# A change to a kernel

A Trainium2 kernel in raw Bass. Each change is traced through the code before it is run; then its result is given, and at the end why.

## The inputs

From the reference program:

~~~python
D_MODEL = 1024
BATCH = 1
SEQ = 1024
DEPTH = 2
DEC_BATCH = 8
DEC_SEQ = 1
PAST_LEN = 2048
PAGE_SIZE = 128
N_EVEN = (DEPTH + 1) // 2
N_ODD = DEPTH // 2
H_A = 4
DK_A = D_MODEL // 8
DV_A = D_MODEL // 8
CONV_A = 4
CHUNK_A = 64
H_B = 8
DH_B = D_MODEL // 16
Q_BLOCK = 128
FORGET_BIAS = 9.0
D_CONV = D_MODEL
CONV_C = 31
N_MEM = 256
H_X = 4
DH_X = D_MODEL // H_X
D_FF = 4 * D_MODEL
EPS = 1e-6
W_QK_A = H_A * DK_A
W_V_A = H_A * DV_A
W_B = H_B * DH_B
W_CONV_A = 2 * W_QK_A + W_V_A
OFF_ZA = W_CONV_A
OFF_AA = OFF_ZA + W_V_A
OFF_BA = OFF_AA + H_A
OFF_QB = OFF_BA + H_A
OFF_KB = OFF_QB + W_B
OFF_VB = OFF_KB + W_B
OFF_FB = OFF_VB + W_B
P_EVEN = OFF_FB + H_B
kernel_name = 'hybrid_gdn_fox_conformer_step'
F32 = jnp.float32
~~~

The reference program's inputs, by name, type and shape:

~~~text
x_prompt: float32 [1, 1024, 1024]
x_sample: float32 [8, 1, 1024]
mem_prompt: float32 [1, 256, 1024]
cache_fox_k: float32 [1, 160, 128, 8, 64]
cache_fox_v: float32 [1, 160, 128, 8, 64]
cache_fox_logf: float32 [1, 160, 128, 8]
page_table: int32 [8, 16]
state_gdn: float32 [1, 8, 4, 128, 128]
state_gdn_conv: float32 [1, 8, 3, 1536]
state_cfm_conv: float32 [1, 8, 30, 1024]
cache_mem_k: float32 [2, 8, 256, 4, 256]
cache_mem_v: float32 [2, 8, 256, 4, 256]
norm_mix: float32 [2, 1024]
w_in_e: float32 [1, 1024, 3600]
conv_a: float32 [1, 4, 1536]
a_log: float32 [1, 4]
dt_bias: float32 [1, 4]
gnorm_a: float32 [1, 128]
b_f: float32 [1, 8]
w_out_e: float32 [1, 1024, 1024]
w_pw1: float32 [1, 1024, 2048]
b_pw1: float32 [1, 2048]
w_dw: float32 [1, 31, 1024]
b_dw: float32 [1, 1024]
ln_g: float32 [1, 1024]
ln_b: float32 [1, 1024]
w_pw2: float32 [1, 1024, 1024]
norm_mem: float32 [2, 1024]
norm_x: float32 [2, 1024]
w_xq: float32 [2, 1024, 1024]
w_xkv: float32 [2, 1024, 2048]
w_xo: float32 [2, 1024, 1024]
norm_f: float32 [2, 1024]
w_up: float32 [2, 1024, 4096]
w_down: float32 [2, 4096, 1024]
norm_out: float32 [1024]
~~~

## The kernel

This version passes the check below. Parts that the changes do not touch are left out, as marked.

~~~python
from contextlib import ExitStack, contextmanager
import concourse.bass as bass
from concourse import mybir
P = 128
D = 1024
KC = D // P
SEQ, NB = 1024, 8
T = SEQ + NB
N3 = T // 3
QT = SEQ // P
PAST, PAGE = 2048, 128
NPG = PAST // PAGE
HA, HB, DHB = 4, 8, 64
HX, DHX, NMEM = 4, 256, 256
CA, CC = 4, 31
EPS = 1e-6
NEG = -1e30
FF_GROUPS = 4
# ... lines 19 to 25 left out
AX = mybir.AxisListType
ds = bass.ds
# ... lines 28 to 30 left out
VOFF, _o = {}, 0
for _n, _w in VECS:
    VOFF[_n] = (_o, _w)
    _o += _w
NVEC = _o
STREAM = [("v_fox", 1), ("k_fox", 1), ("q_fox", 1), ("conv", 3), ("z", 1)]
PAIR0, GROUP0, _p, _g = {}, {}, 0, 0
for _n, _w in STREAM:
    PAIR0[_n], GROUP0[_n] = _p, _g
# ... lines 40 to 55 left out
class Steps:
    def __init__(self, eng, sem):
        self.eng, self.sem, self.n, self.at = eng, sem, 0, None
    def link(self, ins):
        self.n += 1
        ins.then_inc(self.sem, 1)
        self.eng.wait_ge(self.sem, self.n if self.at is None else self.at + self.n)
# ... lines 63 to 67 left out
    def loop(self, trips, per):
        entry = self.n
        with self.eng.Fori(0, trips) as i:
            self.at, self.n = i * per + entry, 0
            yield i
            assert self.n == per, f"{self.n} linked steps in a round, not {per}"
        self.at, self.n = None, entry + trips * per
def build(nc, xT_in, memT_in, vecs_in, x_spill, wall, wallb, wgate_in, st_gconv_in, st_cconv_in, pages_in, kpool, vpool, fpool, st_gdn,
          cmk, cmv, yT, fkT, fv, flf, gdn_p, gconv, gkeep, gdn_s, cconv, ckeep, mkT, mv):
    ctx = ExitStack()
    with ctx:
        def sb(name, shape, dt=F32):
            return ctx.enter_context(nc.sbuf_tensor(name, shape, dt))
        def sem(name):
            return ctx.enter_context(nc.semaphore(name))
# ... lines 83 to 85 left out
        XW = KC * T
        xT = at("xT", 0, [P, KC, T])
        aT = at("aT", XW, [P, KC, T])
        big = at("big", 2 * XW, [P, 12, T])
        hT = at("hT", 2 * XW + 12 * T, [P, KC, T])
        wk = at("wk", 3 * XW + 12 * T, [P, 8850])
# ... lines 92 to 101 left out
        vec = sb("vec", [P, NVEC])
        ident = sb("ident", [P, P])
        ones = sb("ones", [P, P])
# ... lines 105 to 114 left out
        eps = small[:, 48:49]
# ... lines 116 to 118 left out
        ps = ctx.enter_context(nc.psum_tensor("ps", [P, 8, 512], F32))
        def v(name, c=0, n=1):
            return vec[:, VOFF[name][0] + c:VOFF[name][0] + c + n]
        def part(buf, off, *shape):
            n = 1
            for s in shape:
                n *= s
            flat = buf[:, off:off + n]
            if len(shape) == 1:
                return flat
            names = "abcd"[:len(shape)]
            return flat.rearrange(f"p ({' '.join(names)}) -> p {' '.join(names)}",
                                  **{a: s for a, s in zip(names[1:], shape[1:])})
        bigf = big[:, :, :].rearrange("p a b -> p (a b)")
        hTf = hT[:, :, :].rearrange("p a b -> p (a b)")
        aTf = aT[:, :, :].rearrange("p a b -> p (a b)")
        psf = ps[:, :, :].rearrange("p a b -> p (a b)")
        def thirds(ap):
            return ap.rearrange("p (a n) -> p a n", a=3)
        def psum_set(s):
            return ps[:, 3 * s:3 * s + 3, 0:N3]
        in_loaded = sem("in_loaded")
        w_loaded = [sem("w_loaded0"), sem("w_loaded1")]
        consts_ready = sem("consts_ready")
        psum_ready = sem("psum_ready")
        psum_free = sem("psum_free")
        stored = sem("stored")
        act_steps, dve_steps, pool_steps = sem("act_steps"), sem("dve_steps"), sem("pool_steps")
        nm_sq, nm_add, nm_sum, nm_rt, nm_rc, nm_bc, nm_cp, nm_out, nm_t, nm_hi = (sem("nm_" + n) for n in (
            "sq", "add", "sum", "rt", "rc", "bc", "cp", "out", "t", "hi"))
        w_split = sem("w_split")
        n_stored = [0]
        S = {}
        def pool_consts(pool):
# ... lines 153 to 196 left out
            g.memset(ones[:], 1.0).then_inc(consts_ready, 1)
        wgate = part(wk, 8700, KC, 16)
        def sp_loads(sp):
            for dst, src in ((xT[:], xT_in), (vec[:], vecs_in), (wgate, wgate_in),
                             (pages, pages_in), (pagec[:], pages_in.rearrange("a (p b) -> (a p) b", b=1))):
                sp.dma_start(dst, src).then_inc(in_loaded, 16)
            def load(i, s):
                sp.dma_start(w[:, s, :, :], wall[ds(2 * i + s, 1)].rearrange("a p (k n) -> p (a k) n", k=KC))\
                    .then_inc(w_loaded[s], 16)
            for s in range(2):
                load(0, s)
            for s in range(2):
                sp.wait_ge(psum_ready, 9 * (s + 1))
                load(1, s)
            with sp.Fori(2, NPAIRS) as i:
                for s in range(2):
                    sp.wait_ge(psum_ready, i * 4 + (G_V - 8 + 2 * (s + 1)))
# ... lines 214 to 219 left out
            def tiles(t0, t1):
                with sp.Fori(0, (t1 - t0) // 2) as i:
                    for s in range(2):
                        if s == 0:
                            sp.wait_ge(psum_ready, GROUPS_A)
                        sp.wait_ge(w_split, i * 2 + (s + 1 + t0))
                        sp.dma_start(w_raw[:, s, :, :],
                                     wallb[ds(i * 2 + (s + t0), 1)].rearrange("a p (k n) -> p (a k) n", k=KC))\
                            .then_inc(w_loaded[s], 16)
# ... lines 229 to 231 left out
        def split_tile(pool, s, i, t0):
            one = ones[:, :].rearrange("p (a n) -> p a n", a=1).to_broadcast([P, KC, P])
            pool.wait_ge(w_loaded[s], i * 16 + 16 * (NPAIRS + t0 // 2 + 1))
            pool.wait_ge(psum_ready, i * 2 + (GROUPS_A + t0 + s - 1))
# ... lines 236 to 243 left out
        def pool_hand_back(pool, name):
            with pool.Fori(0, 8) as i:
                pool.wait_ge(psum_ready, i + (GROUP0[name] + 1))
                pool.sem_inc(w_split, 1)
        sq, acc0, rbc0 = part(wk, 0, 2, T), part(wk, 2 * T, T), part(wk, 3 * T, T)
# ... lines 249 to 252 left out
        X_NORM, M_NORM, F_NORM = (2, 7), (1, 6), (3, 8)
# ... lines 254 to 286 left out
        def act_norm(act, n, src, width, wait):
# ... lines 288 to 292 left out
        def act_square(act, n, src, width, c):
            if c >= 2:
                act.wait_ge(nm_add, 8 * n + c - 1)
            nc.scalar.activation(bufs(n)[0][:, c % 2, 0:width], src[:, c, :], ACT.Square).then_inc(nm_sq, 1)
# ... lines 297 to 312 left out
        def act_hi(act, n, c):
# ... lines 314 to 316 left out
            nc.scalar.activation(h_hi[:, c, :], tt[:, c % 2], ACT.Copy).then_inc(nm_hi, 1)
        def act_mixed_norms(act, l, name):
# ... lines 319 to 322 left out
            for c in range(KC):
# ... lines 324 to 327 left out
                act.wait_ge(psum_free, GROUP0[name] + c + 1)
                act_square(act, x, xT, T, c)
        def dve_norm(dve, n, width, residual_of=None):
            sq, acc, rbc = bufs(n)
            if residual_of is None:
                for c in range(KC):
                    dve.wait_ge(nm_sq, 8 * n + c + 1)
                    if c == 0:
                        nc.vector.tensor_copy(acc[:, 0:width], sq[:, 0, 0:width]).then_inc(nm_add, 1)
# ... lines 337 to 340 left out
            else:
                g0 = GROUP0[residual_of]
                S["dve"].link(nc.vector.memset(acc, 0.0))
                dve.wait_ge(psum_free, g0)
                with dve.Fori(0, 2) as i:
                    for j in range(4):
                        dve.wait_ge(psum_ready, i * 4 + (g0 + j + 1))
                        nc.vector.tensor_tensor(at_chunk(xT, i * 4 + j), at_chunk(xT, i * 4 + j), psum_set(j % 2), ALU.add)\
                            .then_inc(psum_free, 1)
                        dve.wait_ge(nm_sq, i * 4 + (8 * n + j + 1))
                        dve.wait_ge(nm_add, i * 4 + (8 * n + j))
                        nc.vector.tensor_tensor(acc, acc, sq[:, j % 2], ALU.add).then_inc(nm_add, 1)
# ... lines 353 to 357 left out
        def dve_mixed_norms(dve, l, name):
            m, x, g0 = M_NORM[l], X_NORM[l], GROUP0[name]
            sqm_, accm_, _ = bufs(m)
            sq, acc, _ = bufs(x)
            S["dve"].link(nc.vector.memset(acc, 0.0))
            dve.wait_ge(psum_free, g0)
            for c in range(KC):
                dve.wait_ge(psum_ready, g0 + c + 1)
                nc.vector.tensor_tensor(thirds(xT[:, c, :]), thirds(xT[:, c, :]), psum_set(c % 2), ALU.add)\
                    .then_inc(psum_free, 1)
                if c == 0:
                    for k in range(KC):
# ... lines 370 to 372 left out
                        else:
                            nc.vector.tensor_tensor(accm_, accm_, sqm_[:, k % 2], ALU.add).then_inc(nm_add, 1)
# ... lines 375 to 377 left out
                nc.vector.tensor_tensor(acc, acc, sq[:, c % 2], ALU.add).then_inc(nm_add, 1)
# ... lines 379 to 383 left out
        def dve_scale(dve, n, src, dst, width, gain):
# ... lines 385 to 395 left out
            for c in range(KC):
                if c >= 2:
                    dve.wait_ge(nm_out, OUT0[n] + c - 1)
                nc.vector.scalar_tensor_tensor(out=tt[:, c % 2], in0=src[:, c, :], scalar=v(gain, c), in1=rbc[:, 0:width],
# ... lines 400 to 403 left out
        def pe_product(pe, name, pairs, src, width, wait_src):
            wait_src(pe)
            p0, g0 = PAIR0[name], GROUP0[name]
            cols = [(n * N3, N3) for n in range(3)] if width == T else [(0, width)]
            with pe.Fori(0, pairs) as i:
                for s in range(2):
                    pe.wait_ge(w_loaded[s], i * 16 + 16 * (p0 + 1))
                    for o in range(2):
                        j = 2 * s + o
                        st = (g0 + j) % 2
                        pe.wait_ge(psum_free, i * 4 + (g0 + j - 1))
                        for k in range(KC):
                            for n, (c0, cn) in enumerate(cols):
# ... lines 417 to 422 stand in the diff
                    wait_src(pe, k)
                for n_pass, (wt, src) in enumerate(((w_hi, hi), (w_hi, lo), (w_lo, hi))):
                    for n in range(3):
                        ins = nc.tensor.matmul(ps[:, 3 * (j % 2) + n, 0:N3], wt[:, j % 2, k, :],
                                               src[:, k, n * N3:(n + 1) * N3], start=(k == 0 and n_pass == 0),
                                               stop=(k == KC - 1 and n_pass == 2))
            ins.then_inc(psum_ready, 1)
        def pe_product3(pe, name, rounds, hi, lo, wait_src):
            t0, g0 = TILE0[name], GROUP0[name]
            with pe.Fori(0, rounds) as i:
                for j in range(4):
                    pe.wait_ge(w_split, i * 4 + (t0 + j + 3))
                    pe.wait_ge(psum_free, i * 4 + (g0 + j - 1))
                    product3_tile(pe, j, hi, lo, wait_src if j == 0 else None)
        def pe_product3_mem(pe, name, l, hi, lo, wait_src):
            t0, g0 = TILE0[name], GROUP0[name]
            for j in range(8):
# ... lines 440 to 444 left out
                pe.wait_ge(psum_free, g0 + j - 1)
                product3_tile(pe, j, hi, lo, wait_src if j == 0 else None)
        def epilogue(eng, name, pairs, op):
            g0 = GROUP0[name]
            with eng.Fori(0, pairs) as i:
                for j in range(4):
                    eng.wait_ge(psum_ready, i * 4 + (g0 + j + 1))
                    op(i, j, (g0 + j) % 2).then_inc(psum_free, 1)
        def at_chunk(buf, c):
            return buf[:, ds(c, 1), :].rearrange("p a (b n) -> p (a b) n", b=3)
        def after(*pairs):
            def wait(eng):
                for s, n in pairs:
                    eng.wait_ge(s, n)
            return wait
        def freed(name, pairs):
            return (psum_free, GROUP0[name] + 4 * pairs)
        def store(pool, dst, src):
            n_stored[0] += 1
            pool.dma_start(dst, src).then_inc(stored, 16)
# ... lines 465 to 467 left out
        def pe_values(pe):
            pe.wait_ge(nm_out, 8)
            for s in range(2):
                pe.wait_ge(w_loaded[s], 16)
                for t in range(QT + 1):
                    g = 9 * s + t
                    m = P if t < QT else NB
                    if g >= 2:
                        pe.wait_ge(psum_free, g - 1)
# ... lines 477 to 479 left out
                    ins.then_inc(psum_ready, 1)
        def act_values(act):
            for g in range(18):
                s, t = divmod(g, 9)
                act.wait_ge(psum_ready, g + 1)
# ... lines 485 to 488 left out
                ins.then_inc(psum_free, 1)
        gates_ready, gates_u, gates_exp, gates_done = (sem(n) for n in (
# ... lines 491 to 494 left out
        tile_at = [t * P for t in range(QT)] + [T - P]
# ... lines 496 to 519 left out
        def act_gate_sums(act):
            act.wait_ge(gates_u, 2)
            for src, dst in ((G_GC, G_E), (G_KD, G_KD), (G_EL, G_EL)):
                nc.scalar.activation(gt[:, :, dst, :], gt[:, :, src, :], ACT.Exp).then_inc(gates_exp, 1)
        def dve_gates(dve):
# ... lines 525 to 528 left out
            bias = v("gate_bias", 0, 16).rearrange("p (a n) -> p a n", a=1).to_broadcast([P, 9, 16])
# ... lines 530 to 562 left out
        fox_cst, fox_qk, fox_cb, fox_cbc, fox_s, fox_m, fox_e, fox_pt, fox_ptc, fox_o, fox_on, fox_ot, fox_otc = (
            sem("fox_" + n) for n in ("cst", "qk", "cb", "cbc", "s", "m", "e", "pt", "ptc", "o", "on", "ot", "otc"))
# ... lines 565 to 628 left out
        def act_fox(act):
            act.sem_inc(fox_otc, 1)
            with act.Fori(0, 4) as i:
                for h in range(2):
                    act.wait_ge(fox_cb, i * 2 + (h + 1))
                    nc.scalar.activation(f_neg[:, h, :], psf[:, 0:SEQ], ACT.Copy, scale=-1.0).then_inc(fox_cbc, 1)
# ... lines 635 to 640 left out
                for n in range(NT):
# ... lines 642 to 647 left out
                    nc.scalar.activation(f_pt[:, n % 2, 0:wd], psf[:, 2048:2048 + wd], ACT.Copy).then_inc(fox_ptc, 1)
# ... lines 649 to 651 left out
        def pool_fox(pool):
            pool.wait_ge(*freed("q_fox", 1))
            pool.wait_ge(gates_exp, 6)
            for i in range(4):
# ... lines 656 to 658 left out
                nc.gpsimd.tensor_copy(f_k, kf[:, i, 0:SEQ]).then_inc(fox_qk, 1)
# ... lines 660 to 695 left out
        fs = {n: sem("fs_" + n) for n in fs_names}
# ... lines 697 to 702 left out
        s_sn = part(xTf, 8192, NB, HB)
# ... lines 704 to 710 left out
        s_mx, s_mb, s_sum, s_rs, s_cq = (part(wk, 5764 + 64 * n, NB, HB) for n in range(5))
        s_mc = part(wk, 6100, 1)
        def heads_even_odd(ap, odd):
            return ap.rearrange("p b (c t) -> p t c b", t=2)[:, odd]
        def pool_fox_rows(pool):
            pool.wait_ge(fox_otc, 5)
            for n, src in ((0, qf), (1, kf)):
                dst = (s_q, s_k)[n]
                nc.gpsimd.tensor_copy(dst, src[:, :, SEQ:T]).then_inc(fs["small"], 1)
# ... lines 720 to 723 left out
        def load_pages(eng, src, r, s, done):
            for g in range(4):
                pg = eng.value_load(pages[0:1, ds(r * 8 + (4 * s + g), 1)], min_val=0, max_val=src.shape[0] - 1)
                eng.dma_start(s_ring[:, s, g, :], src[ds(pg, 1)].rearrange("a p n -> p (a n)"))\
                    .then_inc(fs[f"{done}{s}"], 16)
# ... lines 729 to 733 left out
        def pe_fox_rows(pe):
# ... lines 735 to 744 left out
            for c in range(4):
                ins = nc.tensor.transpose(ps[:, 7, c * NB:(c + 1) * NB], vs[:, c * P:(c + 1) * P], ident[0:NB, 0:NB])
# ... lines 747 to 750 left out
            for h in range(HB):
                ins = nc.tensor.transpose(psf[:, 2048 + h * P:2048 + (h + 1) * P],
                                          s_lft.rearrange("p (t h) -> p h t", h=HB)[:, h, :], ident[:])
# ... lines 754 to 756 left out
            for h in range(HB):
                to = psf[:, 2048 + h * P:2048 + (h + 1) * P]
                nc.tensor.matmul(to, later[:], s_lf[:, h, :], start=True, stop=False)
                nc.tensor.matmul(to, s_tot[:, h:h + 1].to_broadcast([P, P]), page_later[:], start=False, stop=True)
            for h in range(HB):
                ins = nc.tensor.matmul(ps[:, 6, h * NB:(h + 1) * NB], lf[:, QT, h:h + 1].to_broadcast([P, P]),
                                       ident[:, P - NB:P], start=True, stop=True)
            ins.then_inc(fs["bias"], 1)
            pe.wait_ge(fs["snp"], 1)
            pe.wait_ge(fs["qbc"], 2)
            for t in range(2):
                ins = nc.tensor.matmul(ps[:, 1 + 2 * t, 0:32], ones[64 * t:64 * t + 64, :], s_qk[64 * t:64 * t + 64, :],
                                       start=True, stop=True)
# ... lines 770 to 784 stand in the diff
        def pool_fox_values(pool, i):
            pool.wait_ge(fs["free"], i * 8 + 34)
            for e in range(2):
                nc.gpsimd.tensor_copy(s_pad[:, e, :, HB * e:HB * e + HB],
                                      s_pr[:, ds(i * 2 + e, 1)].rearrange("p a g h -> p (a g) h")).then_inc(fs["small"], 1)
        def pe_fox_values(pe, i, e, q):
            if (e, q) == (0, 0):
                pe.wait_ge(fs["small"], i * 2 + 4)
            pe.wait_ge(fs[f"vring{q % 2}"], i * 256 + 64 * (2 * e + q // 2 + 1))
            for g in range(4):
# ... lines 795 to 798 left out
        def pe_fox_turn(pe, i):
            pe.wait_ge(fs["pvc"], i * 2 + 1)
            for c in range(4):
                for n in range(2):
                    ins = nc.tensor.matmul(ps[:, 7, c * 2 * HB:(c + 1) * 2 * HB], s_out[:, c * P:(c + 1) * P],
                                           strips[:, n, 0:2 * HB], start=(n == 0), stop=(n == 1))
            ins.then_inc(fs["turned"], 1)
        def act_fox_rows(act):
            act.wait_ge(fs["qb"], 1)
            nc.scalar.activation(s_qb[:, 0:4, :], ps[:, 0:4, :], ACT.Copy).then_inc(fs["qbc"], 1)
            act.wait_ge(fs["lft"], 1)
            nc.scalar.activation(s_lf.rearrange("p h t -> p (h t)"), psf[:, 2048:3072], ACT.Copy).then_inc(fs["lfc"], 1)
            act.wait_ge(fs["qb"], 2)
            nc.scalar.activation(s_qb[:, 4:8, :], ps[:, 0:4, :], ACT.Copy).then_inc(fs["qbc"], 1)
            act.wait_ge(fs["bias"], 1)
            act.wait_ge(fs["lftot"], 1)
            nc.scalar.activation(s_lft, psf[:, 2048:3072], ACT.Copy).then_inc(fs["biasc"], 1)
            nc.scalar.activation(s_cq, ps[:, 6, 0:64].rearrange("p (h b) -> p b h", b=NB), ACT.Copy).then_inc(fs["biasc"], 1)
        def act_fox_soft(act):
            act.wait_ge(fs["by_dve"], 3)
            nc.scalar.activation(s_sc, s_sc, ACT.Exp).then_inc(fs["ex"], 1)
            nc.scalar.activation(s_sn, s_sn, ACT.Exp).then_inc(fs["ex"], 1)
        def act_fox_values(act, i):
            act.wait_ge(fs["free"], i * 8 + 42)
            nc.scalar.activation(s_out, ps[:, 6, :], ACT.Copy).then_inc(fs["pvc"], 1)
# ... lines 824 to 830 left out
        def dve_fox_rows(dve):
# ... lines 832 to 838 left out
            vv.tensor_reduce(s_tot, s_lft.rearrange("p (t h) -> p h t", h=HB), AX.X, ALU.add).then_inc(fs["lftot"], 1)
            dve.wait_ge(fs["sn"], 1)
            for t in range(2):
                ins = vv.tensor_copy(heads_even_odd(s_sn, t), ps[:, 1 + 2 * t, 0:32].rearrange("p (c b) -> p c b", b=NB))
# ... lines 843 to 845 left out
        def dve_key_scores(dve, i, j, link):
            vv = nc.vector
            for s in range(2):
                q = 2 * (j % 2) + s
                dve.wait_ge(fs[f"ring{s}"], i * 256 + 64 * (j + 1))
                dve.wait_ge(fs["free"], i * 8 + (2 * j + s + 2))
                link(vv.tensor_tensor(s_prod.rearrange("p (g n) -> p g n", g=4), s_ring[:, s, :, :],
                                      s_qb[:, ds(i * 2 + j // 2, 1), :].to_broadcast([P, 4, 512]), ALU.mult))
                vv.tensor_reduce(s_sc[:, ds(i * 2 + j // 2, 1), 4 * q:4 * q + 4, :].rearrange("p a g h -> p (a g h)"),
                                 s_prod.rearrange("p (x n) -> p x n", n=DHB), AX.X, ALU.add).then_inc(fs["free"], 1)
        def dve_fox_soft(dve):
            link, vv = S["dve"].link, nc.vector
            dve.wait_ge(fs["free"], 34)
            dve.wait_ge(fs["biasc"], 2)
            link(vv.tensor_tensor(s_sc, s_sc, s_lft.rearrange("p (h b g) -> p b g h", h=HB, b=NB), ALU.add))
            cq = s_cq.rearrange("p b (a h) -> p b a h", a=1).to_broadcast([P, NB, NPG, HB])
# ... lines 862 to 870 stand in the diff
            dve.wait_ge(fs["ex"], 1)
# ... lines 872 to 878 stand in the diff
            vv.tensor_tensor(s_pr, s_sc, rs, ALU.mult).then_inc(fs["by_dve"], 1)
        def dve_fox_out(dve):
            link, vv = S["dve"].link, nc.vector
            dve.wait_ge(fs["pvc"], NB)
            for t in range(2):
                half = slice(64 * t, 64 * t + 64)
# ... lines 885 to 944 stand in the diff
                if h >= 2:
                    act.wait_ge(l2_ps, n0 + h - 1)
                nc.scalar.activation(sq[:, h % 2, :], src[:, h, :], ACT.Square).then_inc(l2_sq, 1)
            act.wait_ge(l2_ps, n0 + heads)
            nc.scalar.activation(l_st[:, 0:9 * heads], ps[:, 6, 0:9 * heads], ACT.Sqrt, bias=eps[:, 0:1], scale=scale)\
# ... lines 950 to 960 stand in the diff
            link(vv.reciprocal(qk_rc, qk_st))
            rc = qk_rc.rearrange("p (k h t) -> p k t h", k=2, t=9)
            link(vv.tensor_scalar(gt[:, :, G_RQ, :], rc[:, 0], float(P) ** -0.5, None, ALU.mult))
            link(vv.tensor_copy(gt[:, :, G_RK, :], rc[:, 1]))
            link(vv.tensor_tensor(gt[:, :, G_RQE, :], gt[:, :, G_RQ, :], gt[:, :, G_E, :], ALU.mult))
            vv.tensor_tensor(gt[:, :, G_RKB, :], gt[:, :, G_RK, :], gt[:, :, G_B, :], ALU.mult).then_inc(l2_rt, 1)
        gd = {n: sem("gd_" + n) for n in ("st", "bc", "n", "p", "dt", "ex", "kt", "vt", "kb", "lt", "l", "lc", "ed",
                                          "b", "x", "xc", "e", "u", "uc", "ws", "vn", "o", "oc", "s")}
        Q8 = 2 * HA * P
        def quad(buf, n):
            return part(buf, n * Q8, 2 * HA, P)
        kn, kb, qn, qg, vS, ktok, vb, kbg = (quad(hTf, n) for n in range(8))
        kd, DT, AT, LT, L_, E_, D_ = (quad(wk, n) for n in range(7))
        X_, B_, u_, wT, vn = DT, (LT, kn), kb, L_, D_
        S_ = part(wk, 7168, HA, P)
        cst = part(wk, 7680, 2, 11, 4)
# ... lines 977 to 979 left out
        def per_token(kind):
            return cst[:, :, kind, :].rearrange("p a (h n) -> p a h n", n=1).to_broadcast([P, 2, HA, P])
        def split(ap):
            return ap.rearrange("p (a h) n -> p a h n", a=2)
        def over8(m):
            return m.rearrange("p (a n) -> p a n", a=1).to_broadcast([P, 2 * HA, P])
        def pool_gdn(pool):
            pool.wait_ge(*freed("z", 1))
            pool.wait_ge(l2_rt, 2)
            pool.wait_ge(fs["by_dve"], 5)
            S["pool"].link(nc.gpsimd.memset(s_pad, 0.0))
            with pool.Fori(0, QT // 2) as i:
                pool.wait_ge(gd["s"], i * 2 + 1)
                pool_fox_values(pool, i)
                nc.gpsimd.tensor_copy(cst, gt[:, ds(i * 2, 2), :, :]).then_inc(gd["st"], 1)
                nc.gpsimd.tensor_copy(split(vS), big[:, 8:12, ds(i * 256, 256)].rearrange("p h (a n) -> p a h n", a=2))\
                    .then_inc(gd["st"], 1)
                pool.wait_ge(gd["kt"], i + 1)
                pool.wait_ge(gd["st"], i * 2 + 2)
# ... lines 999 to 1007 left out
        def pe_gdn(pe):
            mm = nc.tensor.matmul
            def each(op, done, xs=range(2 * HA)):
                for x in xs:
                    ins = op(x)
                ins.then_inc(gd[done], 1)
            with pe.Fori(0, QT // 2) as i:
                pe.wait_ge(gd["st"], i * 2 + 2)
# ... lines 1016 to 1060 left out
        def act_gdn(act):
            act.sem_inc(gd["oc"], 1)
            with act.Fori(0, QT // 2) as i:
                act.wait_ge(gd["p"], i * 4 + 2)
                nc.scalar.activation(ktok, P67, ACT.Copy).then_inc(gd["kt"], 1)
# ... lines 1066 to 1068 left out
                nc.scalar.activation(L_, P01, ACT.Copy).then_inc(gd["lc"], 1)
                for s in range(1, 7):
                    act.wait_ge(gd["x"], i * 6 + s)
                    nc.scalar.activation(X_, P01, ACT.Copy).then_inc(gd["xc"], 1)
# ... lines 1073 to 1077 left out
                nc.scalar.activation(u_, P01, ACT.Copy).then_inc(gd["uc"], 1)
                nc.scalar.activation(wT, P23, ACT.Copy).then_inc(gd["uc"], 1)
# ... lines 1080 to 1083 left out
        def dve_gdn(dve):
            vv = nc.vector
            link = S["dve"].link
            dve.wait_ge(l2_rt, 2)
            vv.memset(S_, 0.0).then_inc(gd["s"], 1)
            with S["dve"].loop(QT // 2, 16) as i:
# ... lines 1090 to 1115 left out
                vv.tensor_tensor(D_, over8(ident[:, :]), D_, ALU.subtract).then_inc(gd["ed"], 1)
# ... lines 1117 to 1134 left out
        gs = {n: sem("gs_" + n) for n in ("st", "cb", "n", "ps", "vn", "vr", "out")}
        NS = HA * NB
        st = part(hTf, 0, NB, HA, P)
# ... lines 1138 to 1141 left out
        def pool_gdn_rows(pool):
            pool.wait_ge(gd["s"], QT + 1)
            store(pool, gdn_p, S_)
            pool.dma_start(st.rearrange("p b h n -> p (b h) n"), st_gdn.rearrange("b h p n -> p (b h) n"))\
                .then_inc(gs["st"], 16)
            pool.wait_ge(fs["out"], 2)
            pool.dma_start(xT[:], xT_in).then_inc(fs["back"], 16)
        def pe_gdn_rows(pe):
# ... lines 1150 to 1156 left out
            pe.wait_ge(gs["st"], 16)
# ... lines 1158 to 1171 left out
        def dve_gdn_rows(dve):
# ... lines 1173 to 1187 left out
            vv.tensor_tensor(cols[:, 8:12], g_qk, pr[:, :, :, 1], ALU.add).then_inc(gs["vn"], 1)
# ... lines 1189 to 1203 left out
        gn = {n: sem("gn_" + n) for n in ("rc", "bc", "u")}
# ... lines 1205 to 1219 left out
        def dve_head_norm(dve):
            link, vv = S["dve"].link, nc.vector
            dve.wait_ge(l2_rt, 3)
# ... lines 1223 to 1263 left out
        def pe_memory(pe, l):
            t0, g0 = TILE0[f"mk{l}"], GROUP0[f"mk{l}"]
# ... lines 1266 to 1384 left out
            nc.tensor.transpose(ps[0:32, 2, 0:P], r_mx.rearrange("p b h -> p (b h)"), ident[:]).then_inc(xa["by_pe"], 1)
# ... lines 1386 to 1458 left out
        def dve_cross(dve, l):
# ... lines 1460 to 1474 left out
            def row(r, e):
# ... lines 1476 to 1498 left out
            vv.tensor_reduce(r_mx, r_sc.rearrange("p b m h -> p b h m"), AX.X, ALU.max).then_inc(xa["by_dve"], 1)
            dve.wait_ge(xa["by_pe"], 3 * l + 1)
            vv.tensor_reduce(r_mc[0:32, :], ps[0:32, 2, 0:P], AX.X, ALU.max).then_inc(xa["by_dve"], 1)
            dve.wait_ge(xa["by_pe"], 3 * l + 2)
# ... lines 1503 to 1505 left out
            vv.tensor_tensor(r_sc, r_sc, over_mem(r_mb), ALU.subtract).then_inc(xa["by_dve"], 1)
            dve.wait_ge(xa["ex"], l + 1)
            vv.tensor_reduce(r_sum, r_sc.rearrange("p b m h -> p b h m"), AX.X, ALU.add).then_inc(xa["by_dve"], 1)
            dve.wait_ge(xa["by_pe"], 3 * l + 3)
# ... lines 1510 to 1514 left out
            ins.then_inc(xa["by_dve"], 1)
# ... lines 1516 to 1520 left out
        ff_sq, ff_hi, ff_lo = sem("ff_sq"), sem("ff_hi"), sem("ff_lo")
        def act_up(act, l, g):
            name = f"up{l}{g}"
            g0 = GROUP0[name]
            n0 = 8 * (FF_GROUPS * l + g)
            act.wait_ge(psum_free, g0)
            if n0 == 0:
                act.sem_inc(ff_lo, 2)
            with act.Fori(0, 2) as i:
                for j in range(4):
                    act.wait_ge(ff_lo, i * 4 + (n0 + j + 1))
                    act.wait_ge(psum_ready, i * 4 + (g0 + j + 1))
                    nc.scalar.activation(thirds(tt[:, j % 2]), psum_set(j % 2), ACT.Relu).then_inc(psum_free, 1)
                    act.wait_ge(ff_sq, i * 4 + (n0 + j + 1))
                    nc.scalar.activation(a_hi[:, ds(i * 4 + j, 1), :].rearrange("p a n -> p (a n)"), tt[:, j % 2], ACT.Copy)\
                        .then_inc(ff_hi, 1)
        def dve_up(dve, l, g):
            g0 = GROUP0[f"up{l}{g}"]
            n0 = 8 * (FF_GROUPS * l + g)
            with dve.Fori(0, 2) as i:
                for j in range(4):
                    dve.wait_ge(psum_free, i * 4 + (g0 + j + 1))
                    nc.vector.tensor_tensor(tt[:, j % 2], tt[:, j % 2], tt[:, j % 2], ALU.mult).then_inc(ff_sq, 1)
                    dve.wait_ge(ff_hi, i * 4 + (n0 + j + 1))
                    chunk = slice(None), ds(i * 4 + j, 1), slice(None)
# ... lines 1546 to 1556 left out
        cm = {n: sem("cm_" + n) for n in ("pad", "st", "glu", "diag", "used", "pv", "out", "sum", "by_pe", "by_act", "xc", "taps", "spill")}
        x4_loaded = [sem(f"x4_loaded{n}") for n in range(8)]
# ... lines 1559 to 1572 left out
        def pool_conformer(pool):
            pool.wait_ge(nm_out, 40)
            nc.gpsimd.memset(glu[:, :, 0:CC - 1], 0.0).then_inc(cm["pad"], 1)
            pool.dma_start(d_st, st_cconv_in).then_inc(cm["st"], 16)
            w0 = VOFF["w_dw"][0] + 4 * CC
            for a in range(4):
                pool.dma_start(d_taps[32 * a:32 * a + 32].rearrange("p g c t -> p g (c t)"),
                               vecs_in[:, w0:w0 + 4 * CC].rearrange("(g p) n -> p g n", g=4)).then_inc(cm["taps"], 16)
        def pool_gates(pool):
            t0 = TILE0["pw1"] + 2
            with S["pool"].loop(4, 4) as i:
                for h in range(2):
                    for s in range(2):
                        split_tile(pool, s, i * 2 + h, t0)
                    pool.wait_ge(psum_free, i * 4 + (GROUP0["pw1"] + 2 * h + 2))
                    x = glu[:, ds(i * 2 + h, 1), CC - 1:].rearrange("p a n -> p (a n)")
                    nc.gpsimd.tensor_tensor(x, x, d_sg[:, h, :], ALU.mult).then_inc(cm["glu"], 1)
        def pe_conv(pe):
            pe.wait_ge(*freed("pw1", 4))
# ... lines 1592 to 1599 left out
        def act_conv_out(act):
            for n in range(8):
                c, half = 4 + n // 2, n % 2
                act.wait_ge(cm["used"], n + 1)
                nc.scalar.activation(glu[:, c, half * 512:half * 512 + 512], ps[:, n, :], ACT.Identity,
                                     bias=v("b_dw", c)).then_inc(cm["pv"], 1)
        def sp_conv(sp):
# ... lines 1607 to 1622 left out
            sp.wait_ge(psum_ready, GROUP0["pw1"] + 16)
# ... lines 1624 to 1627 left out
        def act_pw1(act):
            g0 = GROUP0["pw1"]
            b0 = VOFF["b_pw1"][0]
            act.wait_ge(psum_free, g0)
            act.wait_ge(cm["pad"], 1)
            act.wait_ge(nm_out, 40)
            with act.Fori(0, 4) as i:
                for j in range(4):
                    act.wait_ge(psum_ready, i * 4 + (g0 + j + 1))
                    h = j // 2
                    if j % 2 == 0:
                        nc.scalar.activation(thirds(glu[:, ds(i * 2 + h, 1), CC - 1:].rearrange("p a n -> p (a n)")),
                                             psum_set(0), ACT.Identity, bias=vec[:, ds(i * 2 + (b0 + h), 1)])\
                            .then_inc(psum_free, 1)
                    else:
                        act.wait_ge(cm["glu"], i * 2 + (h + 1))
                        nc.scalar.activation(thirds(d_sg[:, h, :]), psum_set(1), ACT.Sigmoid,
                                             bias=vec[:, ds(i * 2 + (b0 + 8 + h), 1)]).then_inc(psum_free, 1)
        def dve_conformer(dve):
            vv, g0 = nc.vector, GROUP0["pw1"]
            w0, bd = VOFF["w_dw"][0], VOFF["b_dw"][0]
            dve.sem_inc(cm["glu"], 2)
            link = S["dve"].link
            dve.wait_ge(cm["taps"], 64)
# ... lines 1652 to 1662 left out
            dve.wait_ge(cm["st"], 16)
# ... lines 1664 to 1719 left out
        def pe_mean(pe):
# ... lines 1721 to 1725 left out
            ins.then_inc(cm["by_pe"], 1)
# ... lines 1727 to 1730 left out
            ins.then_inc(cm["by_pe"], 1)
        def act_mean(act):
            act.wait_ge(cm["by_pe"], 1)
            nc.scalar.activation(sm[:, 0:9], ps[:, 6, 0:9], ACT.Copy, scale=1.0 / D).then_inc(cm["by_act"], 1)
            act.wait_ge(cm["by_pe"], 2)
            nc.scalar.activation(rbc1, psf[:, 0:T], ACT.Copy).then_inc(cm["by_act"], 1)
        copy_to = lambda dst, scale=1.0: (lambda i, j, st: nc.scalar.activation(at_chunk(dst, i * 4 + j), psum_set(st),
                                                                             ACT.Copy, scale=scale))
        def act_memory(act, l):
            g0, x = GROUP0[f"mk{l}"], X_NORM[l]
            act.wait_ge(psum_free, g0)
            for t in range(16):
                act.wait_ge(psum_ready, g0 + t + 1)
                if t < 8:
                    ins = nc.scalar.activation(m_k[:, t, :], ps[:, 3 * (t % 2), 0:NMEM], ACT.Copy)
                else:
                    ins = nc.scalar.activation(m_v[:, :, (t - 8) * P:(t - 7) * P],
                                               ps[:, 3 * (t % 2), 0:256].rearrange("p (m n) -> p m n", m=2), ACT.Copy)
                ins.then_inc(psum_free, 1)
# ... lines 1750 to 1759 left out
        @block.gpsimd
        def _(pool):
            S["pool"] = Steps(pool, pool_steps)
            pool_consts(pool)
            pool_fox(pool)
            store(pool, fkT.rearrange("(c p) t -> p c t", p=P), kf)
            store(pool, fv[0:SEQ, :].rearrange("(t p) n -> p t n", p=P), vf)
            store(pool, fv[SEQ:T, :], vs)
            store(pool, flf[0:SEQ, :].rearrange("(t p) n -> p t n", p=P), lf[:, 0:QT, :])
            store(pool, flf[SEQ:T, :], lf[P - NB:P, QT, :])
# ... lines 1770 to 1776 stand in the diff
            pool_gdn(pool)
            pool_gdn_rows(pool)
            pool.wait_ge(gs["out"], 1)
            store(pool, gdn_s, st.rearrange("p b h n -> p (b h) n"))
            pool.wait_ge(gn["u"], 4)
            pool.wait_ge(stored, 16 * n_stored[0])
            pool.sem_inc(mix_free, 1)
            pool_split(pool, 0, 2)
            pool.wait_ge(cat_lo, 8)
            pool_cross(pool, 0)
# ... lines 1787 to 1801 left out
        def _(act):
            S["act"] = Steps(act, act_steps)
            act.wait_ge(consts_ready, 1)
            def once(*pairs):
                return lambda eng, c: after(*pairs)(eng) if c == 0 else None
            def behind(name):
                return lambda eng, c: eng.wait_ge(psum_free, GROUP0[name] + c + 1)
            act_norm(act, 0, xT, T, once((in_loaded, 80)))
            act_values(act)
            act_gates(act)
            epilogue(act, "k_fox", 1, copy_to(kf))
            act_gate_sums(act)
            epilogue(act, "q_fox", 1, copy_to(qf, float(DHB) ** -0.5))
# ... lines 1815 to 1823 stand in the diff
            act_squares(act, big[:, 8:12, :], HA, 1.0 / P, sq, l_st)
            act_cat(act)
            def cross(l):
                act_mixed_norms(act, l, ("out", "pw2")[l])
                act_memory(act, l)
                epilogue(act, f"xq{l}", 2, copy_to(q32, float(DHX) ** -0.5))
                act_cross(act, l)
            def mlp(l):
                act_norm(act, F_NORM[l], xT, T, behind(f"xo{l}"))
                act_scale(act, F_NORM[l])
# ... lines 1834 to 1886 left out
            mlp(1)
            dve_scale(dve, 9, xT, y_out, T, "norm_out")
        @block.tensor
        def _(pe):
            pe.wait_ge(consts_ready, 1)
            pe_norm(pe, 0, T)
            pe_values(pe)
            pe_gates(pe)
            pe_product(pe, "k_fox", 1, hT, T, after())
            pe_gate_sums(pe)
# ... lines 1897 to 1906 stand in the diff
            pe_product3_mem(pe, "out", 0, h_hi, h_lo, by_chunk(cat_lo, 0))
            def cross(l):
                pe.wait_ge(nm_out, OUT0[M_NORM[l]] + 8)
                pe_memory(pe, l)
                pe_product3(pe, f"xq{l}", 2, h_hi, h_lo, by_chunk(nm_out, OUT0[X_NORM[l]]))
                pe_cross(pe, l)
                pe_product3(pe, f"xo{l}", 2, h_hi, h_lo, at_once((xa["oc"], 8 * l + 10), (xa["pvc"], 2 * l + 2)))
                pe_norm(pe, F_NORM[l], T)
            cross(0)
# ... lines 1916 to 2003 left out
~~~

## The check

Each version is built for the chip and then run in the instruction-level simulator with its race detector on. The run must end, and the outputs must be finite and agree with the reference within bounds. A version can fail by a data race, a semaphore race, a deadlock, NaN or inf, wrong values, a read of memory that it has not written, or a refusal by the build. The simulator fills memory that was never written with NaN and refuses most reads of bytes that still belong to an earlier tile. The race detector takes semaphore waits and drains, with what follows from them, as order. Queue order serves between TensorE's matmuls and transposes, except in the row-tile case below; on another engine it does not order a compute instruction's write after an earlier compute instruction's read, whatever the distance. It also counts as data races, when nothing orders them, two engines on one PSUM bank and 32-partition quadrant, reads included; two matmuls from different row tiles of one tiling mode into one bank and quadrant; and two Pool instructions in which different Q7 cores both read or both write the same 16 partitions, the cores being counted from each operand's start partition. A wait on an engine's compute instruction covers its earlier compute instructions. Most reads of SBUF or PSUM bytes last written under another tensor's name are refused, padding included.

## Change 1, to the kernel above

~~~diff
--- before.py
+++ after.py
@@ -417,6 +417,23 @@
                                 ins = nc.tensor.matmul(ps[:, 3 * st + n, 0:cn], w[:, s, k, o * P:(o + 1) * P],
                                                        src[:, k, c0:c0 + cn], start=(k == 0), stop=(k == KC - 1))
                         ins.then_inc(psum_ready, 1)
+        def pe_product_with(pe, name, i, src, between):
+            p0, g0 = PAIR0[name], GROUP0[name]
+            for s in range(2):
+                pe.wait_ge(w_loaded[s], 16 * (p0 + i + 1))
+                for o in range(2):
+                    j = 2 * s + o
+                    st = (g0 + j) % 2
+                    pe.wait_ge(psum_free, 4 * i + g0 + j - 1)
+                    for k in range(KC):
+                        for n in range(3):
+                            ins = nc.tensor.matmul(ps[:, 3 * st + n, 0:N3], w[:, s, k, o * P:(o + 1) * P],
+                                                   src[:, k, n * N3:(n + 1) * N3], start=(k == 0), stop=(k == KC - 1))
+                        if (j, k) in between and k < KC - 1:
+                            between[j, k](pe)
+                    ins.then_inc(psum_ready, 1)
+                    if (j, KC - 1) in between:
+                        between[j, KC - 1](pe)
         def product3_tile(pe, j, hi, lo, wait_src=None):
             for k in range(KC):
                 if wait_src is not None:
@@ -770,15 +787,16 @@
             ins.then_inc(fs["sn"], 1)
             pe.wait_ge(fs["biasc"], 2)
             pe.wait_ge(fs["snc"], 1)
-        def pe_fox_soft(pe):
-            pe.wait_ge(*freed("z", 1))
+        def pe_key_max(pe):
             pe.wait_ge(fs["by_dve"], 1)
-            nc.tensor.transpose(ps[0:64, 2, 0:P], s_mx.rearrange("p b h -> p (b h)"), ident[:]).then_inc(fs["by_pe"], 1)
+            nc.tensor.transpose(ps[0:64, 7, 0:P], s_mx.rearrange("p b h -> p (b h)"), ident[:]).then_inc(fs["by_pe"], 1)
+        def pe_key_shift(pe):
             pe.wait_ge(fs["by_dve"], 2)
-            nc.tensor.matmul(ps[:, 3, 0:64], s_mc[0:64, :].to_broadcast([64, P]), ident[0:64, 0:64], start=True, stop=True)\
+            nc.tensor.matmul(ps[:, 7, 128:192], s_mc[0:64, :].to_broadcast([64, P]), ident[0:64, 0:64], start=True, stop=True)\
                 .then_inc(fs["by_pe"], 1)
+        def pe_key_sum(pe):
             pe.wait_ge(fs["by_dve"], 4)
-            nc.tensor.matmul(ps[:, 2, 128:192], ones[:], s_sum.rearrange("p b h -> p (b h)"), start=True, stop=True)\
+            nc.tensor.matmul(ps[:, 7, 192:256], ones[:], s_sum.rearrange("p b h -> p (b h)"), start=True, stop=True)\
                 .then_inc(fs["by_pe"], 1)
         s_pad = part(xTf, 6144, 2, NPG, 32)
         s_out = part(xTf, 5248, 512)
@@ -862,9 +880,9 @@
             link(vv.tensor_tensor(s_sc, s_sc, cq, ALU.add))
             vv.tensor_reduce(s_mx, s_sc.rearrange("p b g h -> p b h g"), AX.X, ALU.max).then_inc(fs["by_dve"], 1)
             dve.wait_ge(fs["by_pe"], 1)
-            vv.tensor_reduce(s_mc[0:64, :], ps[0:64, 2, 0:P], AX.X, ALU.max).then_inc(fs["by_dve"], 1)
+            vv.tensor_reduce(s_mc[0:64, :], ps[0:64, 7, 0:P], AX.X, ALU.max).then_inc(fs["by_dve"], 1)
             dve.wait_ge(fs["by_pe"], 2)
-            link(vv.tensor_tensor(s_mb, ps[:, 3, 0:64].rearrange("p (b h) -> p b h", h=HB), s_sn, ALU.max))
+            link(vv.tensor_tensor(s_mb, ps[:, 7, 128:192].rearrange("p (b h) -> p b h", h=HB), s_sn, ALU.max))
             mb = s_mb.rearrange("p b (a h) -> p b a h", a=1).to_broadcast([P, NB, NPG, HB])
             link(vv.tensor_tensor(s_sn, s_sn, s_mb, ALU.subtract))
             vv.tensor_tensor(s_sc, s_sc, mb, ALU.subtract).then_inc(fs["by_dve"], 1)
@@ -872,7 +890,7 @@
             vv.tensor_reduce(s_sum, s_sc.rearrange("p b g h -> p b h g"), AX.X, ALU.add).then_inc(fs["by_dve"], 1)
             dve.wait_ge(fs["ex"], 2)
             dve.wait_ge(fs["by_pe"], 3)
-            link(vv.tensor_tensor(s_rs, ps[:, 2, 128:192].rearrange("p (b h) -> p b h", h=HB), s_sn, ALU.add))
+            link(vv.tensor_tensor(s_rs, ps[:, 7, 192:256].rearrange("p (b h) -> p b h", h=HB), s_sn, ALU.add))
             link(vv.reciprocal(s_rs, s_rs))
             link(vv.tensor_tensor(s_sn, s_sn, s_rs, ALU.mult))
             rs = s_rs.rearrange("p b (a h) -> p b a h", a=1).to_broadcast([P, NB, NPG, HB])
@@ -885,60 +903,91 @@
                 link(vv.tensor_tensor(s_pv[half], s_v[half], heads_even_odd(s_sn, t)[half], ALU.mult))
                 vv.tensor_tensor(aT[half, 4:8, SEQ:T], s_pv[half], s_o.rearrange("p b (c t) -> p t c b", t=2)[half, t],
                                  ALU.add).then_inc(fs["out"], 1)
-        conv_done, conv_st, conv_pad, conv_silu = (sem("conv_" + n) for n in ("done", "st", "pad", "silu"))
+        conv_done, conv_st, conv_pad, conv_silu, conv_tap = (sem("conv_" + n) for n in ("done", "st", "pad", "silu", "tap"))
         c_raw = part(wk, 6400, T + 3)
         c_tail = part(wk, 7800, 12, 3 + NB)
         c_st = part(wk, 7932, 12, 3, NB)
+        c_row = part(wk, 8220, 4, NB)
         def pool_conv(pool):
             pool.wait_ge(stored, 16 * 5)
             pool.wait_ge(fs["turned"], 1)
             nc.gpsimd.memset(c_raw[:, 0:3], 0.0).then_inc(conv_pad, 1)
             pool.dma_start(c_st, st_gconv_in).then_inc(conv_st, 16)
         def act_conv(act):
-            g0 = GROUP0["conv"]
+            g0, w0 = GROUP0["conv"], VOFF["conv_a"][0]
             act.wait_ge(conv_pad, 1)
-            with act.Fori(0, 3) as i:
-                for j in range(4):
-                    st = (g0 + j) % 2
-                    act.wait_ge(psum_ready, i * 4 + (g0 + j + 1))
-                    nc.scalar.activation(c_tail[:, ds(i * 4 + j, 1), :].rearrange("p a n -> p (a n)"),
-                                         ps[:, 3 * st + 2, N3 - NB - 3:N3], ACT.Copy)
-                    nc.scalar.activation(thirds(c_raw[:, 3:T + 3]), psum_set(st), ACT.Copy).then_inc(psum_free, 1)
-                    act.wait_ge(conv_done, i * 4 + (j + 1))
-                    chunk = big[:, ds(i * 4 + j, 1), :].rearrange("p a n -> p (a n)")
-                    nc.scalar.activation(chunk, chunk, ACT.Silu).then_inc(conv_silu, 1)
+            for c in range(12):
+                st = (g0 + c) % 2
+                act.wait_ge(psum_ready, g0 + c + 1)
+                nc.scalar.activation(c_tail[:, c, :], ps[:, 3 * st + 2, N3 - NB - 3:N3], ACT.Copy)
+                nc.scalar.activation(thirds(c_raw[:, 3:T + 3]), psum_set(st), ACT.Copy).then_inc(psum_free, 1)
+                act.wait_ge(psum_free, g0 + c + 1)
+                nc.scalar.activation(big[:, c, 0:SEQ], c_raw[:, 0:SEQ], ACT.Copy, scale=vec[:, w0 + CA * c:w0 + CA * c + 1])\
+                    .then_inc(conv_tap, 1)
+                if c >= 8:
+                    for h in range(2 * (c - 8), 2 * (c - 8) + 2):
+                        act_qk_square(act, h)
+                act.wait_ge(conv_done, c + c // 4 + 1)
+                nc.scalar.activation(big[:, c, 0:SEQ], big[:, c, 0:SEQ], ACT.Silu).then_inc(conv_silu, 1)
+                if c % 4 == 3:
+                    act.wait_ge(conv_done, c + c // 4 + 2)
+                    nc.scalar.activation(big[:, c - 3:c + 1, SEQ:T], big[:, c - 3:c + 1, SEQ:T], ACT.Silu).then_inc(conv_silu, 1)
+        def act_qk_square(act, h):
+            if h >= 2:
+                act.wait_ge(l2_ps, h - 1)
+            nc.scalar.activation(qk_sq[:, h % 2, :], big[:, h, :], ACT.Square).then_inc(l2_sq, 1)
+        def act_qk_root(act):
+            act.wait_ge(l2_ps, 8)
+            nc.scalar.activation(qk_st, ps[:, 6, 0:72], ACT.Sqrt, bias=eps[:, 0:1], scale=1.0).then_inc(l2_rt, 1)
+        def act_z(act):
+            g0 = GROUP0["z"]
+            for j in range(4):
+                if j == 3:
+                    act_fox_soft(act)
+                act.wait_ge(psum_ready, g0 + j + 1)
+                nc.scalar.activation(thirds(aT[:, j, :]), psum_set((g0 + j) % 2), ACT.Silu).then_inc(psum_free, 1)
         def dve_conv(dve):
             vv, g0, w0 = nc.vector, GROUP0["conv"], VOFF["conv_a"][0]
             dve.wait_ge(stored, 16 * 5)
             dve.wait_ge(conv_st, 16)
             dve.wait_ge(fs["qbc"], 2)
             dve.sem_inc(fs["free"], 2)
-            with S["dve"].loop(3, 4 * 9) as i:
-                link = S["dve"].link
-                for j in range(4):
-                    dve.wait_ge(psum_free, i * 4 + (g0 + j + 1))
-                    chunk = big[:, ds(i * 4 + j, 1), :].rearrange("p a n -> p (a n)")
-                    for t in range(CA):
-                        tap = vec[:, ds(i * 16 + (w0 + 4 * j + t), 1)]
-                        row = c_st[:, ds(i * 4 + j, 1), t, :].rearrange("p a n -> p (a n)") if t < 3 else c_raw[:, SEQ + 3:]
-                        if t == 0:
-                            link(vv.tensor_scalar(chunk[:, SEQ:T], row, tap, None, ALU.mult))
-                            link(vv.tensor_scalar(chunk[:, 0:SEQ], c_raw[:, 0:SEQ], tap, None, ALU.mult))
-                            continue
-                        link(vv.scalar_tensor_tensor(out=chunk[:, SEQ:T], in0=row, scalar=tap, in1=chunk[:, SEQ:T],
-                                                     op0=ALU.mult, op1=ALU.add))
-                        ins = vv.scalar_tensor_tensor(out=chunk[:, 0:SEQ], in0=c_raw[:, t:t + SEQ], scalar=tap,
-                                                      in1=chunk[:, 0:SEQ], op0=ALU.mult, op1=ALU.add)
-                        if t < 3:
-                            link(ins)
-                    ins.then_inc(conv_done, 1)
-                    dve_key_scores(dve, i, j, link)
+            link = S["dve"].link
+            for c in range(12):
+                i, j = divmod(c, 4)
+                chunk = big[:, c, :]
+                tap = lambda t: vec[:, w0 + CA * c + t:w0 + CA * c + t + 1]
+                dve.wait_ge(conv_tap, c + 1)
+                for t in range(1, CA):
+                    ins = vv.scalar_tensor_tensor(out=chunk[:, 0:SEQ], in0=c_raw[:, t:t + SEQ], scalar=tap(t),
+                                                  in1=chunk[:, 0:SEQ], op0=ALU.mult, op1=ALU.add)
+                    if t < CA - 1:
+                        link(ins)
+                ins.then_inc(conv_done, 1)
+                if j == 3:
+                    dve_conv_rows(dve, i)
+                dve_key_scores(dve, i, j, link)
             for j in range(4):
-                dve_key_scores(dve, 3, j, S["dve"].link)
+                dve_key_scores(dve, 3, j, link)
+        def dve_conv_rows(dve, i):
+            link, vv, w0 = S["dve"].link, nc.vector, VOFF["conv_a"][0]
+            chunks = slice(4 * i, 4 * i + 4)
+            taps = vec[:, w0 + 16 * i:w0 + 16 * i + 16].rearrange("p (c t) -> p c t", t=CA)
+            for t in range(CA):
+                row = c_st[:, chunks, t, :] if t < 3 else c_tail[:, chunks, 3:]
+                one = taps[:, :, t:t + 1].to_broadcast([P, 4, NB])
+                if t == 0:
+                    link(vv.tensor_tensor(big[:, chunks, SEQ:T], row, one, ALU.mult))
+                    continue
+                link(vv.tensor_tensor(c_row, row, one, ALU.mult))
+                ins = vv.tensor_tensor(big[:, chunks, SEQ:T], big[:, chunks, SEQ:T], c_row, ALU.add)
+                if t < CA - 1:
+                    link(ins)
+            ins.then_inc(conv_done, 1)
         l2_sq, l2_ps, l2_rt = sem("l2_sq"), sem("l2_ps"), sem("l2_rt")
         l2_n = [0]
         l_st, l_rc = part(wk, 2100, 72), part(wk, 2180, 72)
-        qk_sq, qk_st, qk_rc = part(hTf, 0, 2, T), part(wk, 7440, 72), part(wk, 7520, 72)
+        qk_sq, qk_st, qk_rc = part(aTf, 0, 2, T), part(wk, 7440, 72), part(wk, 7520, 72)
         def act_squares(act, src, heads, scale, sq, l_st):
             n0 = l2_n[0]
             for h in range(heads):
@@ -950,11 +999,13 @@
                 .then_inc(l2_rt, 1)
         def pe_squares(pe, n0, heads, sq):
             for h in range(heads):
-                pe.wait_ge(l2_sq, n0 + h + 1)
-                for t in range(9):
-                    ins = nc.tensor.matmul(ps[:, 6, h * 9 + t:h * 9 + t + 1], sq[:, h % 2, tile_at[t]:tile_at[t] + P],
-                                           ones[:, 0:1], start=True, stop=True)
-                ins.then_inc(l2_ps, 1)
+                pe_square(pe, n0, h, sq)
+        def pe_square(pe, n0, h, sq):
+            pe.wait_ge(l2_sq, n0 + h + 1)
+            for t in range(9):
+                ins = nc.tensor.matmul(ps[:, 6, h * 9 + t:h * 9 + t + 1], sq[:, h % 2, tile_at[t]:tile_at[t] + P],
+                                       ones[:, 0:1], start=True, stop=True)
+            ins.then_inc(l2_ps, 1)
         def dve_norm_gates(dve):
             link, vv = S["dve"].link, nc.vector
             dve.wait_ge(l2_rt, 1)
@@ -1770,7 +1821,7 @@
             pool_fox_rows(pool)
             pool_conv(pool)
             pool_key_pages(pool)
-            pool.wait_ge(conv_silu, 12)
+            pool.wait_ge(conv_silu, 15)
             store(pool, gkeep, st_gconv_in.rearrange("p c j b -> p c (j b)")[:, :, NB:])
             store(pool, ckeep.rearrange("p c (b j) -> p c b j", b=NB), st_cconv_in[:, :, :, 1:])
             store(pool, gconv, c_tail)
@@ -1815,9 +1866,8 @@
             act_fox(act)
             act_fox_rows(act)
             act_conv(act)
-            epilogue(act, "z", 1, lambda i, j, st: nc.scalar.activation(at_chunk(aT, i * 4 + j), psum_set(st), ACT.Silu))
-            act_squares(act, big, 8, 1.0, qk_sq, qk_st)
-            act_fox_soft(act)
+            act_qk_root(act)
+            act_z(act)
             act_gdn(act)
             l2_n[0] = 8
             act.wait_ge(gs["vn"], 1)
@@ -1897,10 +1947,10 @@
             pe_product(pe, "q_fox", 1, hT, T, after())
             pe_fox(pe)
             pe_fox_rows(pe)
-            pe_product(pe, "conv", 3, hT, T, after())
-            pe_product(pe, "z", 1, hT, T, after())
-            pe_squares(pe, 0, 8, qk_sq)
-            pe_fox_soft(pe)
+            pe_product(pe, "conv", 2, hT, T, after())
+            squares = lambda h: lambda pe: pe_square(pe, 0, h, qk_sq)
+            pe_product_with(pe, "conv", 2, hT, {(j, k): squares(2 * j + k // 4) for j in range(4) for k in (3, 7)})
+            pe_product_with(pe, "z", 0, hT, {(2, 7): pe_key_max, (3, 2): pe_key_shift, (3, 5): pe_key_sum})
             pe_gdn(pe)
             pe_gdn_rows(pe)
             pe_head_norm(pe)
~~~

### Trace

Step 1. Hunks in order.
- New `pe_product_with`: one pair-round of a product (banks 0-5, `w_loaded`, `psum_free`, `psum_ready`) with callbacks keyed `(j, k)`.
- `pe_fox_soft` becomes `pe_key_max`, `pe_key_shift` and `pe_key_sum`; outputs move from banks 2 and 3 to bank 7, columns 0:128, 128:192, 192:256.
- `dve_fox_soft` reads those columns of bank 7.
- `conv_tap` and `c_row` (wk 8220, 32 words) are new. `act_conv` is unrolled over 12 chunks, does tap 0 and issues the q/k squares at c >= 8. `act_qk_square`, `act_qk_root` and `act_z` are new. `dve_conv` is unrolled, with `dve_conv_rows` per four chunks. `qk_sq` moves from hTf to aTf.
- `pe_squares` is split into `pe_square`.
- Pool waits `conv_silu` 15 instead of 12.
- ACT order: `act_conv`, `act_qk_root`, `act_z` (with `act_fox_soft` before j = 3).
- PE order: conv for 2 rounds, conv round 2 with squares, z with the key steps.

Step 2. `pe_product_with` arithmetic. For conv with i = 2, `16 * (p0 + i + 1)` uses p0 = 3 (v, k and q take one pair each), giving 96, the sixth load. For z, p0 = 6 and i = 0 give 112. `psum_free` is awaited at `4 * i + g0 + j - 1`, the same number the `Fori` form yields. The set is `(g0 + j) % 2`, unchanged by adding 4i. `ins.then_inc(psum_ready, 1)` sits after the k loop, and callbacks at k < 7 run before the next k, so `ins` is the last product matmul. The counts agree.

Step 3. Can a callback inside a product spoil an accumulation? `pe_square` writes bank 6 with `start=True`, while the open groups are in banks 0-5. The Trainium skill's PSUM page says a first matmul clears bits over its own 2 KiB bank only, so the open sums keep their bits.

Step 4. Who meets the wait inside the callback? The dictionary is `{(j, k): squares(2 * j + k // 4) for j in range(4) for k in (3, 7)}`. Its entries are (0,3) head 0, (0,7) head 1, (1,3) head 2, (1,7) head 3, up to (3,7) head 7. For (0,3), PE is in conv round i = 2, j = 0, which is chunk c = 8, and runs `pe.wait_ge(l2_sq, n0 + h + 1)`, that is `l2_sq` >= 1. This comes after k = 3, before k = 4..7 of chunk 8. At that point chunks 0..7 have been signalled, so `psum_ready` stands at g0 + 8; the increment for chunk 8 is issued only after its k = 7.

Step 5. Where does ACT raise `l2_sq` to 1? In `act_conv`, squares are issued only under `if c >= 8`, with c = 8 giving heads 0 and 1. That round opens with `act.wait_ge(psum_ready, g0 + c + 1)`, which is g0 + 9 at c = 8. ACT's queue is in order, so the square of head 0 lies behind that wait.
- PE needs `l2_sq` = 1 to pass k = 3 of chunk 8.
- ACT needs `psum_ready` = g0 + 9, raised at the end of chunk 8, before its first square.

The question is whether anything else can raise either one.

Step 6. Other incrementers. `l2_sq` is raised in `act_qk_square` and `act_squares`. The printed calls to `act_squares` now stand after `act_z`, behind the same ACT queue, and the q/k call that stood before was removed. For `psum_ready`, the meaning of g0 + c + 1 as "chunk c finished" is fixed by `epilogue`, by `pe_product`, and by the previous `act_conv`, which waited `i * 4 + (g0 + j + 1)` for the same chunk. SP and Pool only wait on it in the printed lines. PE's matmuls start in program order, and its wait stands before k = 4 in its own stream, so chunk 8 cannot be signalled earlier. The cycle PE to ACT to PE is closed on every schedule. A placement one chunk later (heads 0 and 1 during c = 9) would not meet this, but the keys start at j = 0.

Step 7. Do the first eight chunks reach that point? For c = 0, ACT waits `psum_ready` g0+1, copies, waits its own `psum_free` g0+1, writes tap 0 and raises `conv_tap` to 1. DVE waits `conv_tap` 1, does taps 1..3 and raises `conv_done` to 1; ACT waits 0 + 0 + 1. At c = 3 the waits are 4, then 5 for the rows; at c = 4 the wait is 6, with DVE having given 4 + 1 + 1; at c = 7 they are 9 and 10. The key scores ask `free` >= 8i + 2j + s + 2, and the initial `sem_inc` of 2 makes each equal to all earlier reduces. The printed lines show no earlier stall. The page loads for the rings are left out, as they were in the passing kernel's text.

Step 8. Is there a race before chunk 8? ACT now writes big[:, c, 0:SEQ] first instead of DVE. ACT's start is behind `conv_pad` (Pool, after `stored` 80 and `turned`) and `psum_ready` g0+1, which PE raises after its `biasc` 2 and `snc` 1 waits, so earlier PE users and DVE work up to `snc` are covered. The next chunk's overwrite of `c_raw` follows ACT's wait on `conv_done`, raised by the last DVE tap, which read `c_raw`. The rows' read of `c_tail[:, chunks, 3:]` follows the `conv_tap` of the fourth chunk, which covers ACT's earlier tail copies. `c_row` is rewritten at t = 2 only after the linked add of t = 1, and in the next round after linked key-score steps. `qk_sq` in aT is first written at c = 8, which is not reached.

Step 9. Operand legality. Tap 0 is an ACT Copy with a [P, 1] pointer scale. The Trainium skill's ScalarE page says scale may be an immediate or a per-partition pointer. `c_row` ends at 8220 + 32 = 8252, below wgate at 8700, and starts after `c_st`, which ends at 7932 + 288 = 8220. Nothing here suggests a refusal.

Step 10. The later bank 7 steps, briefly. `pe_key_shift` waits `by_dve` 2, after the max read; `pe_key_sum` waits `by_dve` 4, after the shift read; Pool's `by_dve` 5 comes after the sum read. These would hold, but PE does not get there.

Step 11. Weighing. One fault is certain on every schedule and is met in conv chunk 8: PE waits for head 0's square in the middle of the product whose end ACT awaits before issuing that square. Nothing found precedes it. The forecast is that the run stops with PE on `l2_sq` and ACT on `psum_ready`, a deadlock.

Verdict before the run: it deadlocks (chance of passing: 3 in 100).

### Result

The version deadlocked.

~~~text
DeadlockException: Deadlock detected!
simulate(): machine quiescent with 55 timeline(s) still parked — deadlock:
  core 0 I-1756: parked on SemWait { wait: SyncWait { sync_type: semaphore, id: 104, ant_name: Some("psum_ready"), wait_mode: sem_ge_imm, wait_value: Some(35), wait_reg: None }, receive_overhead_ns: 8 }
  core 0 I-19239: parked on SemWait { wait: SyncWait { sync_type: semaphore, id: 104, ant_name: Some("psum_ready"), wait_mode: sem_ge_reg, wait_value: None, wait_reg: Some("SP_tmp_87") }, receive_overhead_ns: 0 }
  core 0 I-19273: parked on SemWait { wait: SyncWait { sync_type: semaphore, id: 150, ant_name: Some("fs_free"), wait_mode: sem_ge_reg, wait_value: None, wait_reg: Some("Pool_tmp_549") }, receive_overhead_ns: 8 }
[cut]
~~~

## Trying a fix

Steps 4 and 5 found it: `psum_ready` 35 in I-1756 is ACT's wait for chunk 8, with conv's g0 = 26 (18 + 4 + 4). The squares must precede that wait; their eight heads are already finished. The message is cut before any `l2_sq` line.

~~~diff
--- before.py
+++ after.py
@@ -919,4 +919,7 @@
             for c in range(12):
                 st = (g0 + c) % 2
+                if c >= 8:
+                    for h in range(2 * (c - 8), 2 * (c - 8) + 2):
+                        act_qk_square(act, h)
                 act.wait_ge(psum_ready, g0 + c + 1)
                 nc.scalar.activation(c_tail[:, c, :], ps[:, 3 * st + 2, N3 - NB - 3:N3], ACT.Copy)
@@ -925,7 +928,4 @@
                 nc.scalar.activation(big[:, c, 0:SEQ], c_raw[:, 0:SEQ], ACT.Copy, scale=vec[:, w0 + CA * c:w0 + CA * c + 1])\
                     .then_inc(conv_tap, 1)
-                if c >= 8:
-                    for h in range(2 * (c - 8), 2 * (c - 8) + 2):
-                        act_qk_square(act, h)
                 act.wait_ge(conv_done, c + c // 4 + 1)
                 nc.scalar.activation(big[:, c, 0:SEQ], big[:, c, 0:SEQ], ACT.Silu).then_inc(conv_silu, 1)
~~~

At c = 8 heads 0 and 1 need no `l2_ps`; at c = 9 to 11 the counts needed come from squares PE has reached. ACT's `psum_free` wait in the round before covers the SiLU writes that each square reads. The new risk is a hazard that the deadlock hid, in aT's earlier use, in the rows or in bank 7 during z; left-out lines keep this uncertain, but a pass is likelier. Chance of passing: 77 in 100.

The patched version passed the check.

The run confirms that the cycle was the only fault the check meets, on the simulator and not on a chip. The patch cures it and keeps the PE placement. It gives up ACT's squares beside DVE's taps of the same chunk, and the evacuation of each chunk from 8 to 11 now stands behind two squares. "The squares must precede that wait" is too strong: PE's squares could instead be placed later. No other printed place shows the slip.

## Why change 1 failed

The rule is the code's own waits with in-order queues: a wait that stands ahead of a chunk's `psum_ready` signal in PE's queue may rest only on work that can finish without that signal.

Before the change, `pe_squares` ran after the whole conv and z products, and ACT's q/k squares stood after the z epilogue, so PE had no product open when it waited.

A chip would hang too (not run): the Trainium skill's page "Debugging Trainium Hangs" names unsatisfiable semaphore waits as a cause of hangs.

The trace in hindsight. The forecast was right. Steps 4 and 5 decided it, and step 6 rightly found no other incrementer to break the cycle.

One wording in step 7 is false: "The page loads for the rings are left out". `load_pages`, which issues them, is printed; the body of `pool_key_pages` is what is not shown. The finding does not rest on it.

The patched version confirms step 9's reading that the operands are legal and step 10's bank 7 steps as far as the check goes, since it keeps them unchanged.

To carry over. When a wait is placed ahead of a signal in an engine's queue, as here between the matmuls of one chunk, check that the awaited semaphore can be raised without that signal, by following the producer's queue back through every wait that stands before the raise, and not only the nearest one.
